# A change to a kernel

A Trainium2 kernel in raw Bass. Each change is traced through the code before it is run; then its result is given, and at the end why.

## The inputs

From the reference program:

~~~python
D_MODEL = 1024
BATCH = 1
SEQ = 512
DEPTH = 2
GRID_W = 64
CHUNK = 128
EPS = 1e-6
MIX_WIDTH = D_MODEL
RET_HEADS = 8
RET_DH = (MIX_WIDTH // 2) // RET_HEADS
RET_WIDTH = RET_HEADS * RET_DH
ROPE_BASE = 10000.0
NA_HEADS = 8
NA_DH = (MIX_WIDTH // 2) // NA_HEADS
NA_WIDTH = NA_HEADS * NA_DH
NA_WIN_R = 8
NA_WIN_C = 16
NA_QBLK = 16
AB_IN_DIM = 4 * RET_WIDTH + 3 * NA_WIDTH
SSD_INNER = 2 * D_MODEL
SSD_HEADDIM = 64
SSD_HEADS = SSD_INNER // SSD_HEADDIM
SSD_GROUPS = 4
SSD_HPG = SSD_HEADS // SSD_GROUPS
SSD_STATE = 128
SSD_CONV = 5
SSD_XBC = SSD_INNER + 2 * SSD_GROUPS * SSD_STATE
SSD_IN_DIM = SSD_INNER + SSD_XBC + 2 * SSD_HEADS
FFN_DIM = 2816
FFN_CONV = 3
N_EVEN = (DEPTH + 1) // 2
N_ODD = DEPTH // 2
CHUNK_2 = 64
N_MIXERS = 4
N_A = len(range(0, DEPTH, N_MIXERS))
N_B = len(range(1, DEPTH, N_MIXERS))
N_C = len(range(2, DEPTH, N_MIXERS))
N_D = len(range(3, DEPTH, N_MIXERS))
Q_BLOCK = 128
MLA_HEADS = 16
MLA_NOPE = 64
MLA_ROPE = 32
MLA_V = 64
def setup_inputs(seed=0):
    out = dict(first_inputs(seed))
    for name, value in second_inputs(seed + 1).items():
        if name != "x":
            out[name + "_2"] = value
    return out
def setup_inputs(seed=0):
    import zlib
    import numpy as np
    out = dict(_drawn_inputs(seed))
    spreads = {}
    factors = {'c_conv_b': 2.952,
     'norm_mix_2': 6.07,
     'norm_ffn_2': 3.682,
     'mla_q_norm_2': 8.0,
     'mla_kv_norm_2': 8.0,
     'mla_q_gain_2': 8.0,
     'mla_k_gain_2': 8.0,
     'mlstm_head_norm_2': 8.0}
    for name, (base, spread) in spreads.items():
        noise = np.random.default_rng([zlib.crc32(name.encode()), seed]).standard_normal(out[name].shape)
        drawn = base * np.exp(spread * noise) if base else spread * noise
        out[name] = __import__('jax').numpy.asarray(drawn.astype(out[name].dtype))
    for name, factor in factors.items():
        out[name] = (out[name] * factor).astype(out[name].dtype)
    return out
~~~

## The kernel

This version passes the check below. Parts that the changes do not touch are left out, as marked.

~~~python
import math
from contextlib import ExitStack
import numpy as np
import concourse.bass as bass
from concourse import mybir
F32 = mybir.dt.float32
F32R = mybir.dt.float32r
ALU = mybir.AluOpType
ACT = mybir.ActivationFunctionType
AX = mybir.AxisListType
P = 128
SEQ = 512
DM = 1024
KT = DM // P
NT = SEQ // P
EPS = 1e-6
HD = 64
BLOCK = 8 * P
RET_HEADS = 8
NA_HEADS = 8
GRID_W = 64
ROWS = SEQ // GRID_W
WIN_R, WIN_C, QBLK = 8, 16, 16
# ... lines 24 to 26 left out
MLA_HEADS, MLA_QK, MLA_NOPE, MLA_ROPE = 16, 96, 64, 32
Q_RANK, KV_RANK = 384, 256
# ... lines 29 to 37 left out
NEG = -1e30
# ... lines 39 to 42 left out
FIRST = {}
# ... lines 44 to 58 left out
TABLES = {"base": [("ident", P), ("ones", P)],
# ... lines 60 to 63 left out
RPB_READ = 48 * 15
# ... lines 65 to 94 left out
    mmask = np.zeros((P, SEQ))
# ... lines 96 to 104 left out
class At:
    def __init__(self, base, r=None, step=4):
        self.base, self.r, self.step = base, r, step
    def __add__(self, k):
        return At(self.base + k, self.r, self.step)
    def half(self):
        return At(self.base // 2, self.r, self.step // 2)
    def quarter(self):
        return At(self.base // 4, self.r, self.step // 4)
    def value(self, mult=1, plus=0):
        b = self.base * mult + plus
        return b if self.r is None else self.r * (self.step * mult) + b
def tiles(eng, lo, hi, group=4):
# ... lines 118 to 125 left out
def build(nc, A, stop=None):
    with ExitStack() as ctx:
        sems = {}
        def sem(name):
            if name not in sems:
                sems[name] = ctx.enter_context(nc.semaphore(name))
            return sems[name]
# ... lines 133 to 135 left out
        def place(name, n, dt=F32, at=None):
# ... lines 137 to 164 left out
        ident, ones = base_t[:, 0:P], base_t[:, P:2 * P]
        bank = [ctx.enter_context(nc.psum_tensor(f"bank{i}", [P, SEQ], F32)) for i in range(8)]
        def tile(m, lo=0, hi=P):
            if isinstance(m, At):
                if m.r is None:
                    m = m.base
                else:
                    return arena[lo:hi, bass.ds(m.value(SEQ), SEQ)]
            return arena[lo:hi, m * SEQ:(m + 1) * SEQ]
        def col(name, i=0, lo=0, hi=P):
            if isinstance(i, At):
                if i.r is not None:
                    return cols[lo:hi, bass.ds(i.value(1, COL[name]), 1)]
                i = i.base
            return cols[lo:hi, COL[name] + i:COL[name] + i + 1]
# ... lines 180 to 196 left out
        MLA_T = table_map("mla", 38 * SEQ)
        CONSTS = {EPS: 0, MLA_QK * EPS: 1, 4 * EPS: 28}
        def const(v, lo=0, hi=P):
# ... lines 200 to 318 left out
        POSTED = (1, 2, 3, 4)
        def act_rsqrt(act, src, dst, scale, eps, done, lo=0, hi=P, power=-0.5):
# ... lines 321 to 407 left out
        def dve_scaled(dve, name, m, norm, out, done, scale=None, view=None, hi=P):
# ... lines 409 to 579 left out
        def pe_row(pe, name, k, lo, hi):
            if lo == 0:
                pe.wait_ge(sem("a_lo"), A0[name] + k + 1)
                pe.wait_ge(sem("w_lo"), FIRST[name] + k + 1 + extra(FIRST[name]))
            for m in BANKS_FREED[name][lo:hi]:
                if k == 0:
                    MIXERS[name][2](pe, m)
                mm = pe_product(pe, name, At(k), m)
            if hi == KT:
                mm.then_inc(sem("w_used"), 1)
# ... lines 590 to 737 left out
        def before(*steps):
            return [(q, n) for q, n in steps if 0 <= n < PAIRS]
# ... lines 740 to 757 left out
        SUM_AT = {"s1": 0, "s2": 1, "s3": 2, "s4": 3}
# ... lines 759 to 820 left out
        def act_mlp_up(act, f):
# ... lines 822 to 832 left out
            def high(q, n):
# ... lines 834 to 840 left out
                else:
                    wait_block(act, f, n, q == "a22")
                    src = block_raw(f, n, q)
# ... lines 844 to 868 left out
            for m in range(PLAIN):
                if m == 0:
# ... lines 871 to 873 left out
                    for j in range(4):
                        ins = act.activation(over_a[:, j * SEQ:(j + 1) * SEQ], xt(j), ACT.Copy, scale=col(g, g0 + j))
# ... lines 876 to 930 left out
        def dve_mlp_up(dve, f):
            name, norm = f"mlp_up{f}", 5 + 2 * f
            g, g0 = NORM_G[norm]
            def tokens(t):
# ... lines 935 to 942 left out
                for j in range(4):
                    less = over_a[:, j * SEQ + HALF_N:(j + 1) * SEQ] if t == "t3" else mT[:, token("t1" if t == "t2" else "t2", j)]
                    ins = dve.scalar_tensor_tensor(out=mT[:, token(t, j)], in0=xt(4 + j)[:, half], scalar=col(g, g0 + 4 + j),
# ... lines 946 to 968 left out
            def low(q, n):
                dve.wait_ge(sem("w_hi"), split(f, q, n))
                src = sum_raw(q) if q in SUM_AT else block_raw(f, n, q)
# ... lines 972 to 1100 left out
        def act_softplus(act, k, t, stages=(0, 1)):
# ... lines 1102 to 1105 left out
            if 1 in stages:
# ... lines 1107 to 1109 left out
                act.activation(r, l, ACT.Exp, scale=-1.0).then_inc(sem("sp_ln"), 1)
        def pe_scores(pe, n0, items, n, before):
            before(pe, n)
            it = items[n]
            if it["max_before"]:
                pe.wait_ge(sem("item_max"), n0 + it["max_before"])
            if it["head_before"]:
                pe.wait_ge(sem("head_max"), n0 + it["head_before"])
            for e in range(2):
                if e == 1 and it["turned_before"]:
                    pe.wait_ge(sem("item_turned"), n0 + it["turned_before"])
                pe.matmul(it["score"][e], it["q"][e], it["k"][e], start=True, stop=True)\
                    .then_inc(sem("item_scored"), 1)
        def turn_at(turn_banks, n, e, w):
            b = turn_banks(n)
            return (bank[b[0]], e * w) if 2 * w <= SEQ else (bank[b[e]], 0)
        def pe_softmax(pe, n0, items, soft, turned, turn_banks, first, before, hook, begun, part=None, turn_ahead=False):
            N = len(items)
            lo, hi = part or (0, N + 3)
            def turn(n):
                w = items[n]["w"]
                first(pe, n)
                if n >= 2:
                    pe.wait_ge(sem("item_turned"), n0 + n - 1)
                for e in range(2):
                    pe.wait_ge(sem("item_normed"), 2 * (n0 + n) + e + 1)
                    out, at = turn_at(turn_banks, n, e, w)
                    for c in range(0, w, P):
                        mm = pe.transpose(out[:, at + c:at + c + P], soft(n, e)[:, c:c + P], ident)
                mm.then_inc(sem("item_transposed"), 1)
            def values(n):
                it = items[n]
                w = it["w"]
                pe.wait_ge(sem("item_turned"), n0 + n + 1)
                it["free"](pe)
                for c in range(w // P):
                    for e in range(2):
                        a = e * w + c * P
                        mm = pe.matmul(it["out"][e], it["v"][e][c], turned(n)[:, a:a + P], start=c == 0, stop=c == w // P - 1)
                mm.then_inc(sem("item_valued"), 1)
# ... lines 1150 to 1162 left out
        def act_softmax(act, n0, items, soft, turned, turn_banks, hook, part=None):
            N = len(items)
            lo, hi = part or (0, N + 3)
            for n in range(lo, hi):
                if 0 <= n - 2 < N:
                    m = n - 2
                    w = items[m]["w"]
                    act.wait_ge(sem("item_transposed"), n0 + m + 1)
                    if m >= 2:
                        act.wait_ge(sem("item_valued"), n0 + m - 1)
                    if 2 * w <= SEQ:
                        ins = act.activation(turned(m)[:, 0:2 * w], bank[turn_banks(m)[0]][:, 0:2 * w], ACT.Copy)
                    else:
                        for e in range(2):
                            ins = act.activation(turned(m)[:, e * w:e * w + w], bank[turn_banks(m)[e]][:, 0:w], ACT.Copy)
                    ins.then_inc(sem("item_turned"), 1)
                if n < N:
                    w = items[n]["w"]
                    act.wait_ge(sem("item_max"), n0 + n + 1)
                    for e in range(2):
# ... lines 1183 to 1189 stand in the diff
                if n < N:
# ... lines 1191 to 1198 stand in the diff
                                                       scale=1.0, scalar=NEG, op0=ALU.add, op1=ALU.max,
                                                       accum_out=stat(2, n, e))
                        if e == 0:
                            ins.then_inc(sem("head_max"), 1)
                        else:
                            dve_order(dve, ins)
                    dve.wait_ge(sem("head_max"), n0 + n + 1)
                    if it["minus"] is None:
                        dve.tensor_scalar(stat(0, n, 0, 2), stat(2, n, 0, 2), -1.0, None, ALU.mult).then_inc(sem("item_max"), 1)
                    else:
                        dve.tensor_tensor(stat(0, n, 0, 2), stat(2, n, 0, 2), it["minus"], ALU.mult).then_inc(sem("item_max"), 1)
                if n >= 1:
                    m = n - 1
                    w = items[m]["w"]
                    dve.wait_ge(sem("item_exp"), 2 * (n0 + m) + 2)
                    dve_order(dve, dve.reciprocal(stat(3, m, 0, 2), stat(1, m, 0, 2)))
                    for e in range(2):
                        dve.tensor_scalar(soft(m, e)[:, 0:w], soft(m, e)[:, 0:w], stat(3, m, e), None, ALU.mult)\
                            .then_inc(sem("item_normed"), 1)
                hook(dve, n)
        def stat(kind, n, e, count=1):
# ... lines 1220 to 1311 left out
        ROTARY = (0, 4, 1, 5, 2, 6, 3, 7)
        def rot_swap(n):
            return sq[:, 0:SEQ] if n == 7 else mT[:, (2 + n % 2) * SEQ:(3 + n % 2) * SEQ]
        def dve_rotary(dve, n, parts=(0, 1, 2)):
# ... lines 1316 to 1327 left out
        def rows(h):
            return (h % 2) * HD, (h % 2) * HD + HD
# ... lines 1330 to 1333 left out
        def pe_retention(pe):
            def scores(s):
                j, t = divmod(s, 4)
                pe.wait_ge(sem("rot_done"), 2 * j + 2)
                if s == 0:
                    pe.wait_ge(sem("ab_read"), 26)
                if s == 1:
                    pe.wait_ge(sem("ab_read"), 28)
                if s == 14:
                    pe.wait_ge(sem("v_turned"), 4)
                if s >= 2:
                    pe.wait_ge(sem("ret_probs"), 2 * s - 2)
                for e in range(2):
                    lo, hi = rows(e)
                    pe.matmul(ret_bank(s, e)[:, :], tile(4 + j, lo, hi)[:, t * P:(t + 1) * P], tile(j, lo, hi),
                              start=True, stop=True).then_inc(sem("ret_scored"), 1)
# ... lines 1350 to 1454 left out
        def na_free(n):
            j, b = divmod(n, 4)
            def free(pe):
                if n == 0:
                    pe.wait_ge(sem("v_shifted"), 32)
                    pe.wait_ge(sem("ret_probs"), 30)
                if b == 0 and j >= 2:
                    pe.wait_ge(sem("na_out"), j - 1)
# ... lines 1463 to 1475 left out
        NA_ITEMS = [na_item(n) for n in range(16)]
# ... lines 1477 to 1487 left out
                act.wait_ge(sem("item_valued"), n + 1)
# ... lines 1489 to 1518 left out
        def pe_na(pe, part):
            def hook(pe, n, place):
                if place != "end":
                    return
                gn_pe(pe, n)
                for k, lo, hi in {15: ((0, 0, 1),), 16: ((1, 0, 1), (0, 1, 2)), 17: ((1, 1, 2), (0, 2, 3), (1, 2, 3)),
                                  18: ((0, 3, 4), (1, 3, 4))}.get(n, ()):
                    pe_row(pe, "ab_out", k, lo, hi)
            pe_softmax(pe, 0, NA_ITEMS, na_soft, na_turned, na_turn_banks, na_first, na_before, hook, 0, part, turn_ahead=True)
        def act_na(act, part):
            def hook(act, n):
                gn_act(act, n)
                if n in (6, 12, 15, 18):
                    na_collect(act, {6: 3, 12: 7, 15: 11, 18: 15}[n])
                if n in (9, 14):
                    act_high(act, "ab_out", At(n // 14))
            act_softmax(act, 0, NA_ITEMS, na_soft, na_turned, na_turn_banks, hook, part)
        def dve_na(dve, part):
            def ready(dve, n):
# ... lines 1538 to 1540 left out
            def hook(dve, n):
                gn_dve(dve, n)
                if n in (10, 15):
                    dve_low_part(dve, "ab_out", At(n // 15))
# ... lines 1545 to 1565 left out
                pe.wait_ge(sem("item_max"), 15)
            if m in (1, 5):
                pe.wait_ge(sem("item_max"), 16)
            if m == 2:
                pe.wait_ge(sem("item_turned"), 16)
# ... lines 1571 to 1745 left out
        def ssd_load(eng, h):
            s = A["cs"]
            src = bass.AP(tensor=s.tensor, offset=s.offset + h * SEQ, ap=[[0, P], [32 * SEQ, 2], [1, SEQ]])
            dst = ssd_row(h, 0, 2).rearrange("p (d s) -> p d s", d=2)
            eng.dma_start(dst, src).then_inc(sem(f"decay_loaded{h % 6}"), 16)
        def pool_decays(pool):
            pool.wait_ge(sem("cs_row"), 2)
            pool.dma_start(A["cs"], ssd_cs).then_inc(sem("rows_stored"), 16)
            def raised(h):
# ... lines 1755 to 1759 left out
                for d, out in enumerate((ssd_raised(h), ssd_back(h))):
                    ins = pool.tensor_tensor(out.rearrange("p (t j) -> p t j", t=NT),
# ... lines 1762 to 1812 left out
        def pe_ssd(pe):
# ... lines 1814 to 1825 left out
            def scores(g, i):
                t = 3 - i
                pe.matmul(bank[t][:, :], tile(BM + g)[:, t * P:(t + 1) * P], tile(CM + g), start=True, stop=True)\
                    .then_inc(sem("ssd_scored"), 1)
# ... lines 1830 to 1864 left out
        def act_ssd(act):
# ... lines 1866 to 1876 left out
            def decay(q):
# ... lines 1878 to 1881 left out
                for e in range(2):
# ... lines 1883 to 1887 left out
                    if t < 3:
                        act.activation(d[:, c + (t + 1) * P:c + SEQ], ssd_row(h, 0)[:, (t + 1) * P:SEQ], ACT.Exp,
                                       bias=ssd_bias(h, t, 0))
# ... lines 1891 to 1914 left out
        def dve_gained(dve, j):
            dve.wait_ge(sem("group_rstd"), j.quarter().value(1, 1))
            y = tile(j + XC)
            dve.scalar_tensor_tensor(out=y, in0=y, scalar=col("cnorm", j), in1=ssd_rs(j), op0=ALU.mult,
                                     op1=ALU.mult).then_inc(sem("ssd_out"), 1)
        def dve_ssd(dve):
            def skip(j):
                y = tile(XC + j)
                dve.wait_ge(sem("ssd_valued"), 4 * (j + 1))
                dve.scalar_tensor_tensor(out=y, in0=y, scalar=col("dskip", j), in1=bank[6 + j % 2][:, :], op0=ALU.mult,
                                         op1=ALU.add).then_inc(sem("ssd_y"), 1)
# ... lines 1926 to 1931 left out
            for q in range(64):
# ... lines 1933 to 1938 left out
                    dve_z(dve, 1)
                if q - 2 in Z_STEPS and Z_STEPS.index(q - 2) % 2 == 1:
# ... lines 1941 to 1948 stand in the diff
            dve_split(dve, At(FIRST["c_out"] + 3))
        def ssd_ready(eng, k):
# ... lines 1951 to 1962 left out
        mla = {n: arena[:, MLA_T[n]:MLA_T[n] + w] for n, w in TABLES["mla"]}
# ... lines 1964 to 1976 stand in the diff
            return over_a[lo:hi, 2 * SEQ:3 * SEQ]
        def mla_sin():
            return over_a[:, 3 * SEQ:4 * SEQ]
        def mla_rq(j):
            return sq[:, 0:SEQ] if j % 2 == 0 else rstd[:, :]
        def hn_tile(i):
            return over_hn[:, i * SEQ:(i + 1) * SEQ]
        def q_rope(g):
            return hn_tile(5 + g)
# ... lines 1986 to 2030 left out
        def act_latent_high(act, i):
            a, b, _, n = RMS[i]
            for m in range(a, b):
                act.wait_ge(sem("mla_hn"), m + 1)
                act.activation(latent_parts(m)[0], tile(32 + m), ACT.Copy).then_inc(sem("mla_hi"), 1)
# ... lines 2036 to 2040 left out
        def dve_latent_norm(dve, i):
# ... lines 2042 to 2044 left out
            dve.wait_ge(sem("mla_rstd"), i + 1)
            for m in range(a, b):
                t = tile(32 + m)
                dve.scalar_tensor_tensor(out=t, in0=t, scalar=col(g, m - a), in1=latent_rstd[i], op0=ALU.mult,
# ... lines 2049 to 2053 left out
                dve.tensor_tensor(latent_parts(m)[1], tile(32 + m), latent_parts(m)[0], ALU.subtract).then_inc(sem("mla_low"), 1)
        def dve_rope_key(dve, stage):
# ... lines 2056 to 2062 stand in the diff
                dve.wait_ge(sem("q_built"), 1)
                dve_rotate(dve, krope(), bank[5], "krope")
                dve.wait_ge(sem("krope"), 3)
                dve.tensor_tensor(krope(), krope(), mla_sin(), ALU.add).then_inc(sem("krope"), 1)
        def dve_rotate(dve, x, turned, done):
            dve.tensor_tensor(mla_sin(), turned[:, :], mla["msin"], ALU.mult).then_inc(sem(done), 1)
            dve_order(dve, dve.tensor_tensor(x, x, mla["mcos"], ALU.mult))
# ... lines 2070 to 2074 left out
        UNITS = [(kind, i if kind == "rope" else 2 * i + x) for i in range(4) for x, kind in ((0, "rope"), (0, "q"), (1, "q"))]
        UNITS += [(kind, j) for j in range(8) for kind in ("k", "v")]
# ... lines 2077 to 2085 stand in the diff
        def wait_proj(eng, i):
            if LAST[i]:
# ... lines 2088 to 2090 left out
        def pe_mla_proj(pe):
            def wait_read(i):
                kind, j = UNITS[i]
                if kind == "rope":
                    pe.wait_ge(sem("rope_read"), 3 * j + 3)
# ... lines 2096 to 2102 stand in the diff
                b, c, kt, k0 = PROJ[i]
# ... lines 2104 to 2112 stand in the diff
                elif i == 0:
                    pe.wait_ge(sem("mla_raw"), 5)
                for k in range(kt):
                    if UNITS[i][0] == "v":
                        t = UNITS[i][1] % NT * P
                        w, a = [part[:, t:t + P] for part in latent_parts(k0 + k)], w_parts(At(b), k * SEQ, SEQ)
                    else:
                        w, a = w_parts(At(b), c + k * P), latent_parts(k0 + k)
                    mm = three(pe, bank[UNIT_BANK[i]][:, :], w, a, k == 0, k == kt - 1)
                mm.then_inc(sem("w_used" if LAST[i] else "proj_done"), 1)
            def turn_rope(g):
# ... lines 2124 to 2128 left out
                elif g == 2:
                    pe.wait_ge(sem("krope"), 3)
                else:
                    pe.wait_ge(sem("mla_rstd"), 2)
                pe.matmul(bank[ROPE_BANK[g]][:, :], mla["mrot"], q_rope(g), start=True, stop=True).then_inc(sem("q_turned"), 1)
            def turn_key():
                pe.wait_ge(sem("krope"), 2)
                pe.wait_ge(sem("mla_rstd"), 1)
                pe.matmul(bank[5][:, :], mla["mrot"], krope(), start=True, stop=True).then_inc(sem("q_turned"), 1)
# ... lines 2138 to 2146 left out
            def key_sums(j):
# ... lines 2148 to 2150 left out
                else:
                    pe.wait_ge(sem("head_rsqrt"), j)
                pe.matmul(bank[6][:, :], mla["half"], pair_squares(8 + j), start=True, stop=True)\
                    .then_inc(sem("head_sum"), 1)
            for i in range(len(UNITS) + 2):
                if i < len(UNITS):
                    project(i)
                if 1 <= i <= len(UNITS):
                    kind, j = UNITS[i - 1]
                    if kind == "rope":
# ... lines 2161 to 2164 left out
                if i >= 2:
                    kind, j = UNITS[i - 2]
                    if kind == "q":
                        query_sums(j)
# ... lines 2169 to 2175 stand in the diff
                    act.wait_ge(sem("head_sum"), s - 2)
                act.activation(pair_squares(s), src[:, :], ACT.Square).then_inc(sem("pair_read"), 1)
            def read(i):
                kind, j = UNITS[i]
                wait_proj(act, i)
                src = bank[UNIT_BANK[i]]
                if kind == "rope":
                    act.activation(q_rope(j), src[:, :], ACT.Copy, scale=col("qgr")).then_inc(sem("rope_read"), 1)
                    for x, mask in enumerate(("even32", "odd32")):
                        if j >= 2:
# ... lines 2186 to 2194 stand in the diff
                else:
                    a = j % NT * DM + j // NT * SEQ
                    act.activation(vs_mla[:, a:a + SEQ], src[:, :], ACT.Copy).then_inc(sem("proj_read"), 1)
            def key_root(j):
                act.wait_ge(sem("head_sum"), 8 + j + 1)
                if j >= 2:
                    act.wait_ge(sem("head_normed"), j - 1)
                act_rsqrt(act, bank[6][:, :], mla_rq(j), 1.0 / MLA_QK, EPS, "head_rsqrt")
            for i in range(len(UNITS) + 2):
                if i < len(UNITS):
# ... lines 2205 to 2211 left out
                if i == 13:
                    act.wait_ge(sem("head_sum"), 8)
                    act_rsqrt(act, bank[1][:, 0:64], q_scale, 1.0, MLA_QK * EPS, "q_scaled")
                    act.wait_ge(sem("q_scaled"), 1)
                    act.activation(q_minus, q_scale, ACT.Copy, scale=-1.0).then_inc(sem("q_scaled"), 1)
                if i == len(UNITS):
                    key_root(7)
# ... lines 2219 to 2225 stand in the diff
                if s < 8:
                    pool.wait_ge(sem("rope_read"), s // 2 * 3 + 2 + s % 2)
                else:
# ... lines 2229 to 2243 stand in the diff
                dve.wait_ge(sem("q_turned"), g + 1 + (g > 0))
                if g == 0:
                    dve.wait_ge(sem("tables_loaded"), 48)
                elif g == 1:
                    dve.wait_ge(sem("krope"), 4)
                else:
# ... lines 2250 to 2260 stand in the diff
                if i == 4:
                    dve_latent_norm(dve, 1)
                if 1 <= i <= len(UNITS) and UNITS[i - 1][0] == "rope":
                    rope(UNITS[i - 1][1])
                if i == 2:
                    dve_rope_key(dve, 1)
                if i == 9:
# ... lines 2268 to 2337 stand in the diff
                    act_high(act, "mla_o", At(n // 4 - 5))
            act_softmax(act, len(NA_ITEMS), MLA_ITEMS, mla_soft, mla_turned, mla_turn_banks, hook, part)
        def dve_mla_soft(dve, part):
            def hook(dve, n):
                if 12 <= n < 16:
                    dve_split_quarter(dve, FIRST["mla_o"] + 1, n - 12)
                if n in (24, 28):
                    dve_low_part(dve, "mla_o", At(n // 4 - 6))
# ... lines 2346 to 2361 stand in the diff
            return over_hn[:, k.base * SEQ:(k.base + 1) * SEQ]
# ... lines 2363 to 2375 stand in the diff
                pe.wait_ge(sem("mla_out"), 8)
        CAP = 15.001
# ... lines 2378 to 2436 left out
        def dve_ml_weights(dve):
# ... lines 2438 to 2440 left out
            dve.tensor_tensor(w_s.rearrange("p (t g) -> p t g", t=NT), cv, gv, ALU.add).then_inc(sem("ml_w"), 1)
# ... lines 2442 to 2481 left out
        def pool_ml(pool):
# ... lines 2483 to 2488 left out
            def column(n):
# ... lines 2490 to 2492 left out
                if t == 0:
                    if h == 2:
                        pool.wait_ge(sem("ml_bottom"), 1)
                    ins = pool.tensor_copy(out, ml_probs(n))
                else:
                    pool.wait_ge(sem("ml_pooled"), n)
                    ins = pool.tensor_tensor(out, out, ml_probs(n)[:, 0:SEQ - t * P], ALU.add)
# ... lines 2500 to 2568 left out
        def act_ml(act):
# ... lines 2570 to 2598 left out
            for n in range(16):
# ... lines 2600 to 2603 left out
                if t < 3:
                    act.activation(ml_exp(n)[:, P:SEQ - t * P], bc_ml[:, h * SEQ + (t + 1) * P:(h + 1) * SEQ], ACT.Exp,
                                   bias=w_s[:, t * 4 + h:t * 4 + h + 1])
# ... lines 2607 to 2636 left out
        def dve_ml(dve):
# ... lines 2638 to 2644 left out
            def clamp(n):
# ... lines 2646 to 2648 left out
                dve.tensor_scalar(ml_clamped(n), bc_ml[:, h * SEQ + t * P:h * SEQ + (t + 1) * P],
                                  w_s[:, t * 4 + h:t * 4 + h + 1], CAP, ALU.add, ALU.min).then_inc(sem("ml_clamped"), 1)
# ... lines 2651 to 2707 left out
        def hidden(kind, base):
            def ready(eng, k):
                eng.wait_ge(sem(kind), k.value(1, base + 1))
            return ready
        def hidden_banks(kind, total):
            def free(pe, m):
                if m < 4:
                    pe.wait_ge(sem(kind), total - 3 + m)
            return free
        def pair_banks(total):
            def free(pe, m):
                if m < 6:
                    pe.wait_ge(sem("mlp_relu"), total - {3: 2, 4: 2, 5: 2, 0: 1, 1: 1, 2: 0}[m])
# ... lines 2721 to 2727 stand in the diff
            MIXERS[f"down{f}"] = (tile, hidden("ffn_hidden", 22 * f), hidden_banks("ffn_u", 44 * (f + 1)))
# ... lines 2729 to 2735 stand in the diff
            return 2
# ... lines 2737 to 2882 left out
def lay_out(inp):
# ... lines 2884 to 2900 left out
    def heads(w, kt, per, width, count):
# ... lines 2902 to 2909 left out
    ukv = a("mla_w_ukv_2")[0].reshape(KV_RANK, MLA_HEADS, 2, HD)
    keys = heads(ukv[:, :, 0].reshape(KV_RANK, -1), 2, 4, P, 8)
# ... lines 2912 to 2918 stand in the diff
    gates = a("mlstm_w_if_2")[0]
    gate_block = np.zeros((DM, P), gates.dtype)
# ... lines 2921 to 2925 left out
    stream = [ab_in, down(a("ab_w_out")[0]), up(a("ffn_w_up")[0], pairs), down(a("ffn_w_down")[0]),
              up(padded(c_in, 0, 41 * P), [40] + [16 + i for i in conv] + list(range(16))), down(a("c_w_out")[0]), up(a("ffn_w_up")[1], pairs), down(a("ffn_w_down")[1]),
              up(a("mla_w_dq_2")[0]), up(dkv[:, :KV_RANK]), up(key_rope),
              heads(query, 3, 2, P, 12), np.stack([part[i].reshape(P, BLOCK) for i in range(2) for part in (keys, values)]),
# ... lines 2930 to 2935 left out
    def tall(v, *firsts):
        out = np.zeros((P, 1), v.dtype)
        n = v.size // len(firsts)
        for i, f in enumerate(firsts):
            out[f:f + n, 0] = v[i * n:(i + 1) * n]
        return out
    kg, qg = a("mla_k_gain_2")[0], a("mla_q_gain_2")[0]
    parts = {"mix_pre": by_feature(a("norm_mix_pre")), "mix_post": by_feature(a("norm_mix_post")),
             "ffn_pre": by_feature(a("norm_ffn_pre")), "ffn_post": by_feature(a("norm_ffn_post")),
             "mix2": by_feature(a("norm_mix_2")), "ffn2": by_feature(a("norm_ffn_2")),
             "gn_g": by_feature(a("ab_ret_gn_g")), "lgam": np.broadcast_to(a("ab_ret_decay_logit").reshape(1, 16), (P, 16)),
             "cw": by_feature(a("c_conv_w")[0].reshape(5, 24, P)[:, conv]), "cb": by_feature(a("c_conv_b").reshape(24, P)[conv]),
# ... lines 2948 to 2954 stand in the diff
             "dtb": tall(a("c_dt_bias").reshape(-1), 0), "alog": tall(a("c_a_log").reshape(-1), 0)}
    cols = np.concatenate([parts[n] for n, _ in COLS], 1)
# ... lines 2957 to 2959 left out
    rows = [rpb.reshape(NA_HEADS, -1)[:, s:s + RPB_READ] for s in (15 * (15 - c) + 7 - r for c in range(QBLK) for r in range(ROWS))]
    out = {"x": a("x")[0].T, "w": w, "cols": cols, "rpb": np.stack(rows).reshape(P, NA_HEADS * RPB_READ)}
    out.update({f"t_{k}": v for k, v in shape_tables().items()})
    return {k: np.ascontiguousarray(v) for k, v in out.items()}
# ... lines 2964 to 2976 left out
~~~

## The check

Each version is built for the chip and then run in the instruction-level simulator with its race detector on. The run must end, and the outputs must be finite and agree with the reference within bounds. A version can fail by a data race, a semaphore race, a deadlock, NaN or inf, wrong values, a read of memory that it has not written, or a refusal by the build. The simulator fills memory that was never written with NaN and refuses most reads of bytes that still belong to an earlier tile.

## Change 1, to the kernel above

~~~diff
--- before.py
+++ after.py
@@ -1183,7 +1183,7 @@
                         act.activation(soft(n, e)[:, 0:w], soft(n, e)[:, 0:w], ACT.Exp, bias=stat(0, n, e),
                                        scale=items[n]["scale"][e], accum_out=stat(1, n, e)).then_inc(sem("item_exp"), 1)
                 hook(act, n)
-        def dve_softmax(dve, n0, items, soft, ready, hook, part=None):
+        def dve_softmax(dve, n0, items, soft, ready, hook, part=None, ring=3):
             N = len(items)
             lo, hi = part or (0, N + 1)
             for n in range(lo, hi):
@@ -1191,8 +1191,8 @@
                     it = items[n]
                     w = it["w"]
                     ready(dve, n)
-                    if n >= 3:
-                        dve.wait_ge(sem("item_transposed"), n0 + n - 2)
+                    if n >= ring:
+                        dve.wait_ge(sem("item_transposed"), n0 + n - ring + 1)
                     for e in range(2):
                         dve.wait_ge(sem("item_scored"), 2 * (n0 + n) + (2 if it["shared"] else e + 1))
                         ins = dve.tensor_tensor_reduce(out=soft(n, e)[:, 0:w], in0=it["score"][e], in1=it["bias"][e],
@@ -1941,8 +1941,9 @@
                     dve_z(dve, 2 + Z_STEPS.index(q - 2) // 2)
                 if q % 4 in (1, 2) and q < 60:
                     dve_diagonal(dve, q // 4 * 2 + q % 4 + 1)
-                if q in (36, 38):
-                    dve_gained(dve, At(q // 2 - 18))
+                if q == 46:
+                    dve_gained(dve, At(0))
+                    dve_gained(dve, At(1))
             dve_low_part(dve, "c_out", At(0))
             skip(15)
             dve_low_part(dve, "c_out", At(1))
@@ -1964,13 +1965,21 @@
         R0, R1 = MLA_NOPE, MLA_QK
         vs_mla = mT
         def mla_soft(n, e):
-            a = (32 + n % 3 * 2 + e) * SEQ
+            a = (30 + n % 4 * 2 + e) * SEQ
             return arena[:, a:a + SEQ]
+        def q_plain(j, lo=0, hi=P):
+            return tile(j, lo, hi)
+        def q_turned_rope(g, lo=0, hi=P):
+            return tile(8 + g, lo, hi)
+        def k_plain(j, lo=0, hi=P):
+            return tile(12 + j, lo, hi)
+        def k_rope(g, lo=0, hi=P):
+            return tile(20 + g, lo, hi)
         def mla_turned(n):
             a = MLA_T["mmask"] + TABLE_WORDS["mla"] + n % 2 * 1024
             return arena[:, a:a + 1024]
         def mla_turn_banks(n):
-            return (2, 3) if n % 2 == 0 else (6, 7)
+            return (6, 7) if n % 2 == 0 else (7, 6)
         def krope_sq():
             return over_a[:, 0:SEQ]
         def krope(lo=0, hi=P):
@@ -2056,7 +2065,7 @@
             raw = tile(37)
             if stage == 0:
                 dve.wait_ge(sem("mla_raw"), 6)
-                dve.tensor_tensor(krope_sq(), raw, raw, ALU.mult).then_inc(sem("krope"), 1)
+                dve.scalar_tensor_tensor(out=krope_sq(), in0=raw, scalar=0.5, in1=raw, op0=ALU.mult, op1=ALU.mult).then_inc(sem("krope"), 1)
                 dve.tensor_scalar(krope(), raw, col("kgr"), None, ALU.mult).then_inc(sem("krope"), 1)
             else:
                 dve.wait_ge(sem("q_turned"), 2)
@@ -2077,9 +2086,9 @@
         PROJ = [(FIRST["mla_q"] + u // 2, u % 2 * 3 * P, 3, 0) for u in range(12)]
         PROJ += [(FIRST["mla_kv"] + j // 4 * 2 + x, j % 4 * (2 * P, 0)[x], 2, 3) for j in range(8) for x in range(2)]
         LAST = [all(later[0] != PROJ[i][0] for later in PROJ[i + 1:]) for i in range(len(PROJ))]
-        UNIT_BANK = [(0, 2, 3)[u % 3] for u in range(12)] + [(5, 7)[j // 6] if kind == "v" else 5 if j == 7 else (4, 7, 3)[j % 3] for kind, j in UNITS[12:]]
+        UNIT_BANK = [(0, 2, 3)[u % 3] for u in range(12)] + [(2, 7)[j // 7] if kind == "v" else (3, 7, 4, 5)[j % 4] for kind, j in UNITS[12:]]
         ROPE_BANK = (4, 4, 5, 6)
-        MLA_EARLY = {24: 0, 26: 1, 28: 2}
+        MLA_EARLY = {26: 0, 28: 1}
         MLA_SPLITS = [0, 2, 4, 6, 8, 10, 12, 16, 22]
         def mla_split(i):
             return At(FIRST["mla_q"] + MLA_SPLITS.index(i) + 2)
@@ -2096,7 +2105,7 @@
                 elif kind == "q":
                     pe.wait_ge(sem("pair_read"), j + 1)
                 elif kind == "k":
-                    pe.wait_ge(sem("head_normed"), j + 1)
+                    pe.wait_ge(sem("key_read"), j + 1)
                 else:
                     pe.wait_ge(sem("proj_read"), j + 1)
             def project(i):
@@ -2104,9 +2113,11 @@
                 pe.wait_ge(sem("w_lo"), b + 1)
                 pe.wait_ge(sem("mla_low"), k0 + kt)
                 earlier = [u for u in range(i) if UNIT_BANK[u] == UNIT_BANK[i]]
-                if UNITS[i] == ("k", 0):
+                if UNITS[i] == ("k", 1):
+                    pe.wait_ge(sem("mla_rstd"), 2)
+                elif UNITS[i] == ("k", 2):
                     pe.wait_ge(sem("q_sin"), 2)
-                elif UNITS[i] == ("v", 0):
+                elif UNITS[i] == ("k", 3):
                     pe.wait_ge(sem("q_sin"), 3)
                 elif earlier:
                     wait_read(earlier[-1])
@@ -2169,7 +2180,7 @@
                     if kind == "k":
                         key_sums(j)
                 if i in MLA_EARLY:
-                    pe_mla_soft(pe, (MLA_EARLY[i], MLA_EARLY[i] + 1))
+                    pe_mla_step(pe, MLA_EARLY[i])
         def act_mla_proj(act):
             def square_pair(s, src):
                 if s >= 3:
@@ -2186,9 +2197,7 @@
                             act.wait_ge(sem("pair_sq"), 2 * (j - 2) + x + 1)
                         act.activation(rope_squares(j, x), src[:, :], ACT.Square, scale=col(mask)).then_inc(sem("rope_read"), 1)
                 elif kind == "q":
-                    for e in range(2):
-                        act.activation(tile(2 * j + e, 0, R0), src[e * R0:(e + 1) * R0, :], ACT.Copy,
-                                       scale=col("qgn", 0, e * R0, (e + 1) * R0))
+                    act.activation(q_plain(j), src[:, :], ACT.Copy, scale=col("qgn"))
                     square_pair(j, src)
                 elif kind == "k":
                     square_pair(8 + j, src)
@@ -2219,7 +2228,7 @@
                 if i >= 2 and UNITS[i - 2] in [("k", j) for j in range(7)]:
                     key_root(UNITS[i - 2][1])
                 if i - 1 in MLA_EARLY:
-                    act_mla_soft(act, (MLA_EARLY[i - 1], MLA_EARLY[i - 1] + 1))
+                    act_mla_soft(act, (2 * MLA_EARLY[i - 1], 2 * MLA_EARLY[i - 1] + 2))
         def pool_mla(pool):
             for s in range(16):
                 pool.wait_ge(sem("pair_read"), s + 1)
@@ -2229,15 +2238,17 @@
                     pool.wait_ge(sem("krope"), 1)
                 other = rope_squares(s // 2, s % 2) if s < 8 else krope_sq()
                 pool.tensor_tensor(pair_squares(s), pair_squares(s), other, ALU.add).then_inc(sem("pair_sq"), 1)
-        def dve_key(dve, j, heads=(0, 1)):
-            dve.wait_ge(sem("head_rsqrt"), j + 1)
-            src = bank[UNIT_BANK[12 + 2 * j]]
-            for e in heads:
-                k, lo, by = tile(16 + 2 * j + e, 0, R1), e * HD, mla_rq(j)
-                dve.scalar_tensor_tensor(out=k[0:R0, :], in0=src[lo:lo + HD, :], scalar=col("kgn", 0, lo, lo + HD),
-                                         in1=by[lo:lo + HD, :], op0=ALU.mult, op1=ALU.mult)
-                ins = dve.tensor_tensor(k[R0:R1, :], krope(lo, lo + MLA_ROPE), by[lo:lo + MLA_ROPE, :], ALU.mult)
-            if 1 in heads:
+        def dve_key(dve, j, parts=("plain", "rope")):
+            by = mla_rq(j)
+            if "plain" in parts:
+                dve.wait_ge(sem("head_rsqrt"), j + 1)
+                dve.scalar_tensor_tensor(out=k_plain(j), in0=bank[UNIT_BANK[12 + 2 * j]][:, :], scalar=col("kgn"), in1=by,
+                                         op0=ALU.mult, op1=ALU.mult).then_inc(sem("key_read"), 1)
+            if "rope" in parts:
+                for e in range(2):
+                    lo = j % 2 * MLA_ROPE + e * HD
+                    ins = dve.tensor_tensor(k_rope(j // 2, lo, lo + MLA_ROPE), krope(lo, lo + MLA_ROPE), by[lo:lo + MLA_ROPE, :],
+                                            ALU.mult)
                 ins.then_inc(sem("head_normed"), 1)
         def dve_mla_proj(dve):
             def rope(g):
@@ -2250,11 +2261,7 @@
                     dve.wait_ge(sem("q_built"), g)
                 dve_rotate(dve, q_rope(g), bank[ROPE_BANK[g]], "q_sin")
                 dve.wait_ge(sem("q_sin"), g + 1)
-                for i, h in enumerate((0, 2, 1, 3)):
-                    lo = i * MLA_ROPE
-                    ins = dve.tensor_tensor(tile(4 * g + h, R0, R1), q_rope(g)[lo:lo + MLA_ROPE, :], mla_sin()[lo:lo + MLA_ROPE, :],
-                                            ALU.add)
-                ins.then_inc(sem("q_built"), 1)
+                dve.tensor_tensor(q_turned_rope(g), q_rope(g), mla_sin(), ALU.add).then_inc(sem("q_built"), 1)
             for i in range(len(UNITS) + 2):
                 if i in MLA_SPLITS:
                     dve_split(dve, mla_split(i))
@@ -2268,70 +2275,97 @@
                     dve_latent_low(dve, 1)
                 if i == 12:
                     dve.wait_ge(sem("krope"), 4)
-                if i in MLA_EARLY:
-                    dve_mla_soft(dve, (MLA_EARLY[i], MLA_EARLY[i] + 1))
+                if i == 26:
+                    dve_mla_soft(dve, (0, 1))
                 if 2 <= i < 28 and UNITS[i - 2][0] == "k":
                     dve_key(dve, UNITS[i - 2][1])
+            dve_mla_soft(dve, (1, 3))
+            dve_key(dve, 7, ("plain",))
             dve_mla_soft(dve, (3, 5))
-            dve_key(dve, 7, (0,))
-            dve_mla_soft(dve, (5, 6))
-            dve_key(dve, 7, (1,))
-        def mla_free(n):
-            j, b = divmod(n, 4)
-            def free(pe):
-                if n == 0:
-                    pe.wait_ge(sem("proj_read"), 4)
-                    pe.wait_ge(sem("head_normed"), 7)
-                if n == 4:
-                    pe.wait_ge(sem("proj_read"), 8)
-                    pe.wait_ge(sem("head_normed"), 8)
-                if b == 0 and j >= 2:
-                    pe.wait_ge(sem("mla_out"), j - 1)
-            return free
+            dve_key(dve, 7, ("rope",))
         def mla_block(n):
-            return (n + 1 * (n > 3)) % 4
+            return (n // 2 + (n > 7)) % 4
         def mla_item(n):
-            j, b = n // 4, mla_block(n)
+            j, b, e2 = n // 8 * 2 + n % 2, mla_block(n), n % 2 * 2
             w, heads_, m = (b + 1) * P, (2 * j, 2 * j + 1), 4 * j + b
-            apart = n > 4 and b == 0
-            score = [bank[3][:, e * P:e * P + w] if apart else bank[3 - e if n == 3 else e][:, 0:w] for e in range(2)]
-            return {"w": w, "score": score, "shared": apart, "turned_before": 1 if n == 3 else 0,
-                    "max_before": 0 if apart or n == 3 else n - 1 if n == 4 or n > 5 and mla_block(n - 1) == 0 else n, "head_before": 0,
-                    "q": [tile(h, 0, R1)[:, b * P:(b + 1) * P] for h in heads_],
-                    "k": [tile(16 + h, 0, R1)[:, 0:w] for h in heads_], "bias": [mla["mmask"][:, SEQ - w:SEQ]] * 2,
+            return {"w": w, "score": [bank[e2 + e][:, 0:w] for e in range(2)], "shared": False,
+                    "bias": [mla["mmask"][:, SEQ - w:SEQ]] * 2,
                     "scale": [q_scale[:, 2 * m + e:2 * m + e + 1] for e in range(2)], "minus": q_minus[:, 2 * m:2 * m + 2],
                     "v": [[vs_mla[:, t * DM + h * HD:t * DM + (h + 1) * HD] for t in range(b + 1)] for h in heads_],
-                    "out": [bank[4 + j % 2][rows(e)[0]:rows(e)[1], b * P:(b + 1) * P] for e in range(2)], "free": mla_free(n)}
+                    "out": [bank[4 + j % 2][rows(e)[0]:rows(e)[1], b * P:(b + 1) * P] for e in range(2)]}
         MLA_ITEMS = [mla_item(n) for n in range(32)]
         def mla_collect(act, j):
-            act.wait_ge(sem("item_valued"), len(NA_ITEMS) + 4 * j + 4)
+            act.wait_ge(sem("item_valued"), len(NA_ITEMS) + j // 2 * 8 + 7 + j % 2)
             act.activation(over_hn[:, j * SEQ:(j + 1) * SEQ], bank[4 + j % 2][:, :], ACT.Copy).then_inc(sem("mla_out"), 1)
-        def pe_mla_soft(pe, part):
-            def before(pe, n):
-                if n == 0:
+        def pe_mla_step(pe, s):
+            n0 = len(NA_ITEMS)
+            def scores(s):
+                g, b = s // 4, mla_block(2 * s)
+                w, c = (b + 1) * P, b * P
+                if s == 0:
                     pe.wait_ge(sem("pair_read"), 8)
                     pe.wait_ge(sem("q_built"), 4)
-                if n % 4 == 0:
-                    pe.wait_ge(sem("head_normed"), n // 4 + 1)
-                if n == 3:
-                    pe.wait_ge(sem("head_normed"), 6)
-            def first(pe, n):
+                    pe.wait_ge(sem("q_scaled"), 2)
+                    pe.wait_ge(sem("proj_read"), 7)
+                    pe.wait_ge(sem("head_normed"), 5)
+                else:
+                    pe.wait_ge(sem("item_max"), n0 + 2 * s)
+                pe.wait_ge(sem("head_normed"), 2 * g + 2)
+                for x in range(2):
+                    for e in range(2):
+                        lo, hi = rows(e)
+                        pe.matmul(bank[2 * x + e][:, 0:w], q_plain(2 * g + x, lo, hi)[:, c:c + P],
+                                  k_plain(2 * g + x, lo, hi)[:, 0:w], start=True, stop=False)
+                for x in range(2):
+                    for e in range(2):
+                        lo = x * MLA_ROPE + e * HD
+                        pe.matmul(bank[2 * x + e][:, 0:w], q_turned_rope(g, lo, lo + MLA_ROPE)[:, c:c + P],
+                                  k_rope(g, lo, lo + MLA_ROPE)[:, 0:w], start=False, stop=True).then_inc(sem("item_scored"), 1)
+            def turn(n):
+                w = MLA_ITEMS[n]["w"]
+                if n == 0:
+                    pe.wait_ge(sem("head_rsqrt"), 8)
                 if n == 1:
-                    pe.wait_ge(sem("head_rsqrt"), 8)
-                if n == 2:
-                    pe.wait_ge(sem("head_normed"), 6)
-                if n == 3:
                     pe.wait_ge(sem("proj_read"), 8)
-            def hook(pe, n, place):
-                rows_ = {(31, "end"): ((0, 0, 2),), (32, "turn"): ((1, 0, 2),), (33, "values"): ((0, 2, 3), (1, 2, 3)),
-                         (34, "values"): ((0, 3, 4), (1, 3, 4))}
-                for k, lo, hi in rows_.get((n, place), ()):
-                    pe_row(pe, "mla_o", k, lo, hi)
-            pe_softmax(pe, len(NA_ITEMS), MLA_ITEMS, mla_soft, mla_turned, mla_turn_banks, first, before, hook, 0, part)
+                both = n and max(w, MLA_ITEMS[n - 1]["w"]) > SEQ // 2
+                if n >= 2 or both:
+                    pe.wait_ge(sem("item_turned"), n0 + n - 1 + both)
+                for e in range(2):
+                    pe.wait_ge(sem("item_normed"), 2 * (n0 + n) + e + 1)
+                    out, at = turn_at(mla_turn_banks, n, e, w)
+                    for c in range(0, w, P):
+                        mm = pe.transpose(out[:, at + c:at + c + P], mla_soft(n, e)[:, c:c + P], ident)
+                mm.then_inc(sem("item_transposed"), 1)
+            def values(n):
+                it, j = MLA_ITEMS[n], n // 8 * 2 + n % 2
+                w = it["w"]
+                pe.wait_ge(sem("item_turned"), n0 + n + 1)
+                if n < 2:
+                    pe.wait_ge(sem("proj_read"), 4)
+                    pe.wait_ge(sem("key_read"), 7 + n)
+                elif n % 8 < 2:
+                    pe.wait_ge(sem("mla_out"), j - 1)
+                for c in range(w // P):
+                    for e in range(2):
+                        a = e * w + c * P
+                        mm = pe.matmul(it["out"][e], it["v"][e][c], mla_turned(n)[:, a:a + P], start=c == 0, stop=c == w // P - 1)
+                mm.then_inc(sem("item_valued"), 1)
+            if s < 16:
+                scores(s)
+            for x in range(2):
+                if s >= 2:
+                    values(2 * s - 4 + x)
+                if s == 17 and x == 0:
+                    pe_row(pe, "mla_o", 1, 2, 4)
+                if 1 <= s <= 16:
+                    turn(2 * s - 2 + x)
+                if s == 16:
+                    for k, lo, hi in (((0, 0, 2),), ((0, 2, 4), (1, 0, 2)))[x]:
+                        pe_row(pe, "mla_o", k, lo, hi)
         def act_mla_soft(act, part):
             def hook(act, n):
-                if n % 4 == 3 and n > 4 or n == 34:
-                    mla_collect(act, 7 if n == 34 else n // 4 - 1)
+                if n >= 10 and n % 8 in (2, 3):
+                    mla_collect(act, (n - 8) // 8 * 2 + n % 2)
                 if 8 <= n < 12:
                     act_split_quarter(act, FIRST["mla_o"] + 1, n - 8)
                 if n in (20, 24):
@@ -2346,16 +2380,17 @@
             def ready(dve, n):
                 if n == 0:
                     dve.wait_ge(sem("q_scaled"), 2)
-            dve_softmax(dve, len(NA_ITEMS), MLA_ITEMS, mla_soft, ready, hook, part)
+            dve_softmax(dve, len(NA_ITEMS), MLA_ITEMS, mla_soft, ready, hook, part, ring=4)
         def pe_mla(pe):
             pe_mla_proj(pe)
-            pe_mla_soft(pe, (3, 35))
+            for s in range(2, 18):
+                pe_mla_step(pe, s)
         def act_mla(act):
             act_mla_proj(act)
-            act_mla_soft(act, (3, 35))
+            act_mla_soft(act, (4, 36))
         def dve_mla(dve):
             dve_mla_proj(dve)
-            dve_mla_soft(dve, (6, 33))
+            dve_mla_soft(dve, (5, 33))
         def mla_ready(eng, k):
             eng.wait_ge(sem("mla_out"), k.value(1, 1))
         def mla_src(k):
@@ -2363,13 +2398,9 @@
         def mla_banks(pe, m):
             n0 = len(NA_ITEMS)
             if m == 0:
-                pe.wait_ge(sem("item_max"), n0 + 31)
+                pe.wait_ge(sem("item_max"), n0 + 32)
             if m == 4:
                 pe.wait_ge(sem("mla_out"), 7)
-            if m == 2:
-                pe.wait_ge(sem("item_turned"), n0 + 31)
-            if m == 3:
-                pe.wait_ge(sem("item_max"), n0 + 32)
             if m == 6:
                 pe.wait_ge(sem("item_turned"), n0 + 32)
             if m == 5:
@@ -2721,7 +2752,7 @@
             return free
         MIXERS = {"ab_out": (ab_src, ab_ready, ab_free), "c_out": (ssd_src, ssd_ready, ssd_free),
                   "mla_o": (mla_src, mla_ready, mla_banks), "ml_out": (ml_src, ml_ready, ml_banks)}
-        BANKS_FREED = {"ab_out": (4, 0, 1, 5, 2, 3, 6, 7), "mla_o": (0, 1, 4, 2, 3, 6, 7, 5),
+        BANKS_FREED = {"ab_out": (4, 0, 1, 5, 2, 3, 6, 7), "mla_o": (0, 1, 2, 3, 6, 7, 4, 5),
                        "c_out": (5, 3, 2, 1, 0, 6, 7, 4), "ml_out": (1, 2, 3, 4, 5, 6, 0, 7), "mlp_down0": (6, 7, 3, 4, 5, 0, 1, 2),
                        "mlp_down1": (6, 7, 3, 4, 5, 0, 1, 2)}
         for f in range(2):
@@ -2729,7 +2760,7 @@
             MIXERS[f"mlp_down{f}"] = (tile, hidden("sum_pool", hidden_scaled(f, 0) - 1), pair_banks(32 * (f + 1)))
         POST = {0: ("mix_post", 0), 1: ("ffn_post", 0), 2: ("mix_post", 8), 3: ("ffn_post", 8)}
         FIRST_ROWS = {"ab_out": ((0, 4, 6), (1, 4, 6), (0, 6, 8), (1, 6, 8)),
-                      "mla_o": ((0, 4, 5), (1, 4, 5), (0, 5, 8), (1, 5, 8)),
+                      "mla_o": ((0, 4, 6), (1, 4, 6), (0, 6, 8), (1, 6, 8)),
                       "c_out": ((0, 0, 7), (1, 0, 2), (1, 2, 6), (0, 7, 8), (1, 6, 7), (1, 7, 8)),
                       "ml_out": ((0, 0, 4), (1, 0, 4), (0, 4, 8), (1, 4, 8))}
         def begun(name):
@@ -2912,7 +2943,7 @@
     values = ukv[:, :, 1].reshape(2, P, 2, SEQ).transpose(2, 1, 0, 3)
     dkv = a("mla_w_dkv_2")[0]
     key_rope = np.zeros((DM, P), dkv.dtype)
-    key_rope[:, 0:MLA_ROPE] = key_rope[:, MLA_NOPE:MLA_QK] = dkv[:, KV_RANK:]
+    key_rope[:] = np.tile(dkv[:, KV_RANK:], (1, P // MLA_ROPE))
     uq = a("mla_w_uq_2")[0].reshape(Q_RANK, MLA_HEADS, MLA_QK)
     query = np.concatenate([uq[:, hs, lo:hi].reshape(Q_RANK, P) for g in range(0, MLA_HEADS, 4) for hs, lo, hi in
                             (([g, g + 2, g + 1, g + 3], MLA_NOPE, MLA_QK), ([g, g + 1], 0, MLA_NOPE), ([g + 2, g + 3], 0, MLA_NOPE))], 1)
@@ -2948,7 +2979,7 @@
              "dskip": by_feature(np.repeat(a("c_d_skip")[0], HD)), "cnorm": by_feature(a("c_norm_g")),
              "fw": by_feature(a("ffn_conv_w").reshape(6, 44, P)[:, pairs]), "fb": by_feature(a("ffn_conv_b").reshape(2, 44, P)[:, pairs]),
              "qn": by_feature(a("mla_q_norm_2")), "kvn": by_feature(a("mla_kv_norm_2")), "qgn": tall(np.tile(qg[:MLA_NOPE], 2), 0),
-             "qgr": tall(np.tile(qg[MLA_NOPE:], 4), 0), "kgr": tall(np.tile(kg[MLA_NOPE:], 2), 0, MLA_NOPE),
+             "qgr": tall(np.tile(qg[MLA_NOPE:], 4), 0), "kgr": tall(np.tile(kg[MLA_NOPE:], 4), 0),
              "even32": (np.arange(P)[:, None] // MLA_ROPE % 2 == 0).astype(np.float32),
              "odd32": (np.arange(P)[:, None] // MLA_ROPE % 2 == 1).astype(np.float32), "kgn": tall(np.tile(kg[:MLA_NOPE], 2), 0),
              "bif": tall(a("mlstm_b_if_2")[0], 0, FGATE), "hnorm": by_feature(a("mlstm_head_norm_2")),
~~~

### Trace

1. Hunks in order.
 - `dve_softmax` gains `ring`.
 - `dve_gained(0)` and `dve_gained(1)` move from q=36 and 38 to q=46.
 - `mla_soft` becomes tiles 30..37 in a ring of 4. Queries move to tiles 0..7 and 8..11, keys to 12..19 and 20..23. Turn banks are 6 and 7.
 - `krope_sq` is scaled by 0.5.
 - `UNIT_BANK`, `MLA_EARLY` and the projection waits change, with a new semaphore `key_read`.
 - ACT copies a whole query pair. `dve_key` splits into plain and rope.
 - Items are reordered, and `pe_mla_step` replaces `pe_softmax` for MLA.
 - `mla_collect`, the parts, `mla_banks`, `BANKS_FREED`, `FIRST_ROWS`, `key_rope` and `kgr` change.

2. Ring. With ring=3 the wait is `n0 + n - 2`, as before. With ring=4, item n waits for n-3 transposes, so item n-4 has been transposed, and it held the same tiles. n=4 waits for 1. The NA caller keeps the default.

3. `dve_gained` at q=46. Does an engine need `ssd_out` 1 or 2 before DVE reaches q=46? The ACT lines that call the high part of "c_out", and the storage behind `ssd_rs`, are left out. The printed consumer on DVE, `dve_low_part(dve, "c_out", At(0))`, stands after the loop. The wait on `group_rstd` is kept inside the call. Whether ACT waits for `ssd_out` too early stays open.

4. Head algebra. Rope unit g holds heads 4g, 4g+2, 4g+1, 4g+3 in blocks 0..3. A score uses `lo = x * MLA_ROPE + e * HD`: (x,e)=(1,0) gives block 1, head 4g+2, and (0,1) gives block 2, head 4g+1. Both agree with pair 2g+x, head e. `dve_key` writes j=2g+x at the same lo, and `by` at that row belongs to half e. The key norm now sums 64 rows holding two copies of each square times 0.5, the former sum. `key_rope` is 4×32=128 columns and `kgr` is tiled 4 times, so every krope row is filled.

5. Operand legality. Contractions start at 0 or 64 with 64 rows, then at 0, 64, 32, 96 with 32 rows, and both operands share the start. The Trainium skill's TensorE page lists 0/32/64/96 as row tile positions. Its PSUM page warns about different row tiles writing one bank at once. Bank 0 gets rows 0-63 then 0-31; bank 1 gets 64-127 then 64-95; bank 2 gets 0-63 then 32-63; bank 3 gets 64-127 then 96-127. Each pair shares rows of the array, so they are not disjoint tiles. Neighbouring matmuls on disjoint rows use different banks. `start=True` comes once per bank, and the second matmul covers the same 0:w columns, so accumulation is right.

6. Projection banks. k0..k7 use 3,7,4,5,3,7,4,5; v0..v6 use 2; v7 uses 7.
 - k0 waits for unit 11 (q7): `pair_read` 8.
 - v0 waits for unit 10 (q6): `pair_read` 7.
 - k1 waits for `mla_rstd` 2.
 - k2 on bank 4 follows ropes 0 and 1: `q_sin` 2.
 - k3 on bank 5 follows rope 2: `q_sin` 3.
 - k4..k7 wait for `key_read` 1..4.
 - v7 waits for k5: `key_read` 6, which DVE gives at i=24.

7. Step 0 at PE i=26 writes banks 0..3. Bank 0's last reader is rope 3, before `pair_read` 8 in ACT order. Bank 1 has `q_scaled` 2, bank 2 has `proj_read` 7 (v6), and bank 3 has `head_normed` 5 (k4). Can the wait be met? ACT reads unit 25 without needing step 0, and DVE did key 4 at i=22. PE's `key_sums(6)` precedes it and needs `head_rsqrt` 6, given by ACT at i=24. Then DVE handles item 0 and key 6, which needs ACT's `key_root(6)` at i=26, independent of DVE's item 0.

8. The early tail. ACT i=27 takes exps 0 and 1; exp 1 needs DVE n=1, which needs only step 0. PE i=28 does `key_sums(7)` with `head_rsqrt` 7, then step 1. Scores wait for `item_max` n0+2. `turn(0)` on bank 6 waits for `head_rsqrt` 8: ACT i=28 gives it, since `key_root(7)` needs `head_normed` 6 (key 5) and `head_sum` 16. `turn(1)` on bank 7 waits for `proj_read` 8. Item 1 is normed at DVE n=2, whose scores stand at the head of step 1. ACT i=29 takes n=2,3; exp 3 needs DVE n=3, after `dve_key(7, plain)`, which needs `head_rsqrt` 8 already given. No cycle.

9. Step 2: scores wait for max 4; values(0) on bank 4 waits for `key_read` 7, and values(1) on bank 5 for `key_read` 8, given before DVE n=3. DVE n=4 needs step 2's scores, issued before those values.
 Step 3: values(2), turn(4) with w=384, so `both` waits for `item_turned` 4, given by ACT n=5, which needs valued 2 and transposed 4, both from step 2. turn(5) waits for turned 5: ACT n=6 needs valued 3, and values(2) is already issued.
 At item 8 (w=256 after 512) `both` is true. Item 9 waits for turned 8, so item 7 has left both banks.

10. Middle output handover: values(8) waits for `mla_out` 1. Collect j=0 is ACT hook n=10, waiting for valued 7. Its turn needs transpose 9, from step 5, and exp 10 uses scores(5). values(9) waits for `mla_out` 2, from hook n=11, which needs nothing after turn(9). Blocks are 0,0,1,1,2,2,3,3, then 1,1,2,2,3,3,0,0: each pair gets four. Item 6 is the last of j=0 and 7 that of j=1, as `+ 7 + j % 2` counts. `proj_read` 8 was awaited by PE in turn(1), before heads 8 and up are valued.

11. End. Step 16: values(28), turn(30) with turned 30 from ACT n=31 (valued 28 suffices), then row 0 on banks 0,1 after `item_max` n0+32. DVE n=31 needed only step 15. Rows on banks 2,3 follow in PE order. turn(31) gets its norm from DVE n=32. Row 1 on banks 2,3 comes in step 17. `FIRST_ROWS` then covers banks 6,7 after `item_turned` n0+32, and 4 and 5 after `mla_out` 7 and 8, from ACT n=34 and 35; part (4,36) reaches both. Every bank gets row 0 before row 1. The high and low parts (ACT 20, 24; DVE 24, 28) come after `mla_out` 2.

12. New tiles. Soft 30,31 is first written by DVE at i=26, while v7's projection may run. Do the latent parts lie there? `latent_parts` is left out. Formerly key 7 took 30,31 later than this. Tiles 32..37 are first written later than before. q and k tiles are written before `q_built` 4, `pair_read` 8 and `head_normed` 2g+2. The split of key 7 is covered by `head_normed` 8 at g=3.

13. Weighing. No printed line gives a fault. The riskiest new access is scores writing bank 3 over k4's output, closed by `pe.wait_ge(sem("head_normed"), 5)`. Open points are the shift to q=46 against unseen ACT lines (a deadlock if ACT asks early) and unseen storage in tiles 30,31. The forecast is a pass.

Verdict before the run: it passes the check (chance of passing: 75 in 100).

### Result

The version passed the check. It also gave the right result on a Trainium2 chip.

## Why change 1 passed

A near version deadlocked:

~~~text
DeadlockException: Deadlock detected!
simulate(): machine quiescent with 33 timeline(s) still parked — deadlock:
  core 0 I-1059: parked on SemWait { wait: SyncWait { sync_type: semaphore, id: 150, ant_name: Some("sum_copied"), wait_mode: sem_ge_imm, wait_value: Some(1), wait_reg: None }, receive_overhead_ns: 8 }
  core 0 I-15045: parked on SemWait { wait: SyncWait { sync_type: semaphore, id: 218, ant_name: Some("mla_out"), wait_mode: sem_ge_imm, wait_value: Some(7), wait_reg: None }, receive_overhead_ns: 29 }
[cut]
~~~

From that version to this one:

~~~diff
--- before.py
+++ after.py
@@ -2753,5 +2753,5 @@
         MIXERS = {"ab_out": (ab_src, ab_ready, ab_free), "c_out": (ssd_src, ssd_ready, ssd_free),
                   "mla_o": (mla_src, mla_ready, mla_banks), "ml_out": (ml_src, ml_ready, ml_banks)}
-        BANKS_FREED = {"ab_out": (4, 0, 1, 5, 2, 3, 6, 7), "mla_o": (0, 1, 4, 2, 3, 6, 7, 5),
+        BANKS_FREED = {"ab_out": (4, 0, 1, 5, 2, 3, 6, 7), "mla_o": (0, 1, 2, 3, 6, 7, 4, 5),
                        "c_out": (5, 3, 2, 1, 0, 6, 7, 4), "ml_out": (1, 2, 3, 4, 5, 6, 0, 7), "mlp_down0": (6, 7, 3, 4, 5, 0, 1, 2),
                        "mlp_down1": (6, 7, 3, 4, 5, 0, 1, 2)}
@@ -2761,5 +2761,5 @@
         POST = {0: ("mix_post", 0), 1: ("ffn_post", 0), 2: ("mix_post", 8), 3: ("ffn_post", 8)}
         FIRST_ROWS = {"ab_out": ((0, 4, 6), (1, 4, 6), (0, 6, 8), (1, 6, 8)),
-                      "mla_o": ((0, 4, 5), (1, 4, 5), (0, 5, 8), (1, 5, 8)),
+                      "mla_o": ((0, 4, 6), (1, 4, 6), (0, 6, 8), (1, 6, 8)),
                       "c_out": ((0, 0, 7), (1, 0, 2), (1, 2, 6), (0, 7, 8), (1, 6, 7), (1, 7, 8)),
                       "ml_out": ((0, 0, 4), (1, 0, 4), (0, 4, 8), (1, 4, 8))}
~~~

The easiest place to break is the end of `pe_mla_step`, where "mla_o" product rows are issued among the last attention items. At s=16 PE issues `turn(31)` and then the row call `(0, 2, 4)`, which takes entries 2 and 3 of `BANKS_FREED["mla_o"]`. Here these are banks 2 and 3. `mla_banks` has no wait of its own for them, because the wait on bank 0, `item_max` n0+32, already came earlier on PE.

In the near version the list is `(0, 1, 4, 2, 3, 6, 7, 5)`, so entry 2 is bank 4 and PE waits for `mla_out` 7. The seventh `mla_out` comes from `mla_collect(act, 6)`, which waits for `item_valued` n0+31. That count is `values(30)`, issued by the same PE stream only at s=17, behind the wait. The cycle closes on every schedule, and the message shows a wait parked on "mla_out" with value 7. The message names no engine, so reading that line as PE's wait is likely. The `sum_copied` wait is likely downstream.

The passing list puts 4 and 5 last, and `FIRST_ROWS` `(0, 6, 8)` reaches them after the last step. The rule comes from the code: waits are met in order on one engine's stream.

The trace in hindsight. The forecast was right. Step 11 decided it: it ran s=16 and 17, put banks 2 and 3 in the early rows, and placed 4 and 5 after `mla_out` 7 and 8 from ACT n=34 and 35. It did not say that an early use of bank 4 would deadlock, and step 13 ranked bank 3 over k4's output as riskiest instead. Step 3 rested on the left-out ACT lines for "c_out", and step 12 on the left-out `latent_parts`. The pass settles, in the simulator, that the move to q=46 does not deadlock and that tiles 30 and 31 hold nothing still needed. The chip's correct result is a separate run.

To carry over. When product rows are interleaved with the last items on the same engine, check for each bank in the list that the semaphore freeing it does not depend on work issued later on that engine.
